# A change to a kernel

A Trainium2 kernel in raw Bass. Each change is traced through the code before it is run; then its result is given, and at the end why.

## The inputs

From the reference program:

~~~python
D_MODEL = 1024
BATCH = 1
SEQ = 512
DEPTH = 1
HEAD_DIM = 64
DIFF_HEADS = 4
DIFF_V_DIM = 2 * HEAD_DIM
DSA_HEADS = 4
DSA_LATENT = 128
DSA_V_DIM = 64
IDX_HEADS = 8
IDX_DIM = 32
DSA_TOPK_MAX = 256
MOBA_HEADS = 4
MOBA_BLOCK = 256
MOBA_TOPK_MAX = 3
N_BUCKETS = 32
MAX_DISTANCE = 128
N_BIAS_HEADS = DIFF_HEADS + DSA_HEADS + MOBA_HEADS
D_FF = 4 * D_MODEL
Q_BLOCK = 128
MOBA_Q_CHUNK = 32
EPS = 1e-6
A_Q = DIFF_HEADS * 2 * HEAD_DIM
A_K = DIFF_HEADS * 2 * HEAD_DIM
A_V = DIFF_HEADS * DIFF_V_DIM
B_Q = DSA_HEADS * DSA_LATENT
B_KV = DSA_LATENT
B_IQ = IDX_HEADS * IDX_DIM
B_IK = IDX_DIM
B_IW = IDX_HEADS
C_QKV = MOBA_HEADS * HEAD_DIM
G_COLS = 3 * D_MODEL
SPLIT_SIZES = (A_Q, A_K, A_V, B_Q, B_KV, B_IQ, B_IK, B_IW, C_QKV, C_QKV, C_QKV, G_COLS)
IN_COLS = A_Q + A_K + A_V + B_Q + B_KV + B_IQ + B_IK + B_IW + 3 * C_QKV + G_COLS
DEPTH_2 = 2
DEEPNORM_ALPHA = (2 * DEPTH_2) ** 0.25
DEEPNORM_BETA = (8 * DEPTH_2) ** -0.25
LN_EPS = 1e-5
CONV_CH = D_MODEL
def setup_inputs(seed=0):
    out = dict(first_inputs(seed))
    for name, value in second_inputs(seed + 1).items():
        if name != "x":
            out[name + "_2"] = value
    return out
def setup_inputs(seed=0):
    import zlib
    import numpy as np
    out = dict(_drawn_inputs(seed))
    spreads = {}
    factors = {'norm_mix': 4.771,
     'gate_b': 8.0,
     'diff_subln': 7.499,
     'dsa_kv_norm': 8.0,
     'norm_mlp': 3.163,
     'even_conv_b_2': 8.0,
     'even_conv_ln_g_2': 8.0,
     'even_conv_ln_b_2': 8.0,
     'even_ssm_conv_b_2': 8.0,
     'even_d_skip_2': 8.0,
     'even_ssm_norm_g_2': 8.0,
     'odd_head_norm_g_2': 8.0}
    for name, (base, spread) in spreads.items():
        noise = np.random.default_rng([zlib.crc32(name.encode()), seed]).standard_normal(out[name].shape)
        drawn = base * np.exp(spread * noise) if base else spread * noise
        out[name] = __import__('jax').numpy.asarray(drawn.astype(out[name].dtype))
    for name, factor in factors.items():
        out[name] = (out[name] * factor).astype(out[name].dtype)
    return out
~~~

## The kernel

This version passes the check below. Parts that the changes do not touch are left out, as marked.

~~~python
import math
from contextlib import ExitStack
import numpy as np
import concourse.bass as bass
from concourse import mybir
F32 = mybir.dt.float32
F32R = mybir.dt.float32r
ALU = mybir.AluOpType
ACT = mybir.ActivationFunctionType
AX = mybir.AxisListType
P = 128
D = 1024
S = 512
KC = D // P
NT = S // P
NEG = -1.0e30
TAKEN = -3.0e38
HEADS = 4
# ... lines 19 to 23 left out
FF = 4 * D
# ... lines 25 to 39 left out
XBC = D + 2 * 2 * 128
XBC_C = XBC // P
EV_VAL, EV_GATE, EV_Z, EV_XBC, EV_DT = 0, D, 2 * D, 3 * D, 3 * D + XBC
# ... lines 43 to 47 left out
WC = 128
RAW_SLOTS = 5
HIGH_SLOTS = 3
SPLIT_AHEAD = HIGH_SLOTS - 1
ARENA = 25728
# ... lines 53 to 58 stand in the diff
ADA_PLACES = tuple(4864 + 1024 * j for j in range(7)) + tuple(14848 + 1024 * j for j in range(6))
ADA_LATE = 40
STEPS = range(16)
XBC_ORDER = (0, 1, 2, 3, 8, 10, 4, 5, 6, 7, 9, 11)
XBC_FIRST = 10
# ... lines 64 to 86 left out
class Progress:
    def __init__(self, sem, name, known):
        self.sem, self.name, self.known = sem, name, known
        self.count, self.marks = 0, {}
    def up(self, *mark, by=1):
        self.count += by
        if mark:
            self.marks[mark] = self.count
        return by
    def at(self, *mark):
        return 1 if self.known is None else self.known[mark]
# ... lines 98 to 100 left out
    def wait_ge(self, progress, *mark):
        value = mark[0] if isinstance(mark[0], int) else progress.at(*mark)
        if value > self.seen.get(progress.name, 0):
            self.seen[progress.name] = value
            self.e.wait_ge(progress.sem, value)
class Ring:
    def __init__(self, name, bufs, rings, after=None):
        self.bufs, self.after, self.known = bufs, after, rings.known and rings.known[name]
        self.place, self.freed, self.n = {}, {}, 0
        self.holds, self.out, self.before = [None] * len(bufs), set(), {}
        self.progress = rings.progress
        rings.made[name] = self
    def until(self, i):
        if self.holds[i] is None:
            return self.after.ended(i) if self.after else (self.progress["pe"], 0)
        if self.known is None:
# ... lines 117 to 119 left out
    def ended(self, i):
        if self.known is None:
            return self.progress["pe"], 1
        key = self.known["holds"][i]
        if key is None:
# ... lines 125 to 129 left out
        self.before[key] = progress.name, count
        self.holds[i], self.place[key] = key, i
        self.out.add(i)
    def held(self, *key):
        if self.known is None:
# ... lines 135 to 139 left out
    def take(self, *key):
        while self.n % len(self.bufs) in self.out:
            self.n += 1
        i = self.n % len(self.bufs)
        self.n += 1
        freed = self.until(i)
        self.holds[i], self.place[key] = key, i
        return self.bufs[i], freed
    def of(self, *key):
        return self.bufs[0 if self.known is None else self.known["place"][key]]
    def free(self, progress, *key):
        self.freed[key] = progress.name, progress.count
# ... lines 152 to 159 left out
        self.name, self.m, self.dram, self.x, self.tokens = name, m, dram, x, tokens
        self.split, self.first, self.final, self.pair, self.apart = split, first, final, pair, apart
        self.out = out or (name, m)
        self.kc, self.cols = dram[0].shape[0] // P, sum(d.shape[1] for d in dram)
# ... lines 164 to 168 left out
def columns_of(name, w, c0, cols, x, tokens=S, lead=False):
    return [Unit(name, m, [w[:, c0 + m * P:c0 + (m + 1) * P]], x, tokens, pair=lead and m == 0) for m in range(cols // P)]
def in_parts(name, parts, groups):
    return [Unit(name, m, [w[:, m * P:(m + 1) * P]], x, first=p == 0, final=p == len(parts) - 1, out=(name, m),
                 apart=group == groups[-1])
            for group in groups for p, (w, x) in enumerate(parts) for m in group]
def plan(A):
    w_in, even, odd, e_out = A["w_in"][0], A["even_w_in_2"][0], A["odd_w_in_2"][0], A["even_w_out_2"][0]
    ada = [Unit("ada", m, [A["ada_w"][0][:, m * P:(m + 1) * P]], split=False) for m in range(48)]
    rest = iter(ada[16:ADA_LATE])
    plans = {"mod": [Unit("mod", 2 * k + h, [A["ada_w"][0][k * P:(k + 1) * P, h * D:(h + 1) * D]], split=False)
                     for k in range(KC) for h in range(2)]}
    project = (columns_of("av", w_in, COL_AV, 512, "X0", lead=True) + columns_of("aq", w_in, COL_AQ, 512, "X0")
               + columns_of("ak", w_in, COL_AK, 512, "X0"))
# ... lines 183 to 185 left out
    fill = iter(columns_of("cv", w_in, COL_CV, 256, "X0") + columns_of("bq", w_in, COL_BQ, 512, "X0")
                + columns_of("kv", w_in, COL_BKV, P, "X0") + columns_of("iq", w_in, COL_IQ, 256, "X0") + [ik, iw])
    for i in range(17):
        plans["diff", i] = [next(fill)] if i % 4 and i < 15 else []
        plans["diff", i] += [next(rest)] if i % 4 < 2 else []
    def branch(n, w, x):
        gates, outs = [], []
        for m in range(KC):
            c = COL_G + n * D + m * P
            gates.append(Unit("gate", n * KC + m, [w_in[:, c:c + P]], "X0"))
            outs.append(Unit("branch", n * KC + m, [w[:, m * P:(m + 1) * P]], x))
        return gates[:1] + [u for two in zip(gates[1:], outs) for u in two] + outs[-1:]
    fill = iter(columns_of("cq", w_in, COL_CQ, 256, "X0") + columns_of("ck", w_in, COL_CK, 256, "X0")
                + branch(0, A["w_br_a"][0], "ya"))
    for i in range(6):
        plans["index", i] = [next(fill), next(rest)]
    for i in range(17):
        plans["moba", i] = [u for u in (next(fill, None) if i % 4 or i in (8, 12) else None,) if u]
    fill = iter(branch(2, A["w_br_c"][0], "yc"))
    for i in range(17):
        plans["dsa", i] = [next(fill)] if i else []
        plans["dsa", i] += [next(rest)] if i % 4 < 2 else []
    assert not next(rest, None) and not next(fill, None)
    units = branch(1, A["w_br_b"][0], "yb")
    plans["b first"], plans["b second"], plans["b fill"] = units[:1], units[1:2], ada[ADA_LATE:ADA_LATE + 3]
    plans["branch b"] = []
    late = iter(ada[ADA_LATE + 3:])
    for u in units[2:]:
        plans["branch b"] += [u] + ([next(late)] if u.name == "branch" and u.m % KC < 5 else [])
    def before_norm(stage, units):
        plans[stage] = units[:-TAIL]
        plans[stage, "tail"] = units[-TAIL:]
    def after_norm(stage, units):
        plans[stage, "lead"] = units[:LEAD]
        return units[LEAD:]
    before_norm("w_o", columns_of("wo", A["w_o"][0], 0, D, "X1", lead=True))
    def mlp(stage, w1, w2, x):
        plans[stage, "ff1"] = after_norm((stage, "ff1"), columns_of(("ff1", stage), w1, 0, FF, x))
        parts = [(w2[i * D:(i + 1) * D, :], ("f", stage, i)) for i in range(4)]
        before_norm((stage, "ff2"), in_parts(("ff2", stage), parts, (range(4), range(4, KC - TAIL), range(KC - TAIL, KC))))
    mlp(0, A["w_ff1"][0], A["w_ff2"][0], "X2")
# ... lines 227 to 231 left out
    plans["ev gv"] = after_norm("ev", units)
    plans["ev gv"].insert(1, Unit("dt", 0, [even[:, EV_DT:EV_DT + SSM_HEADS]], "X3"))
    units = columns_of("xbc", even, EV_XBC, XBC, "X3")
    units = [units[m] for m in XBC_ORDER]
    plans["ev xbc"], plans["ev xbc end"] = units[:XBC_FIRST], units[XBC_FIRST:]
    def memory(li):
        m = ("mem", li)
        return iter([Step(("memory", li), k) for k in range(0, KC, 2)]
                    + columns_of(("mv", li), A["xa_w_v_2"][li], 0, D, m, MEM)
                    + columns_of(("mk", li), A["xa_w_k_2"][li], 0, D, m, MEM))
    zs, kv = iter(columns_of("z", even, EV_Z, D, "X3")), memory(0)
    for st in STEPS:
        plans["scan", st] = [next(zs)] if st % 2 else []
    yout = iter(columns_of("yout", e_out[D:2 * D, :], 0, D, "y2", lead=True))
    plans["y lead"] = [next(yout) for _ in range(3)]
    plans["gated"] = [next(kv) for _ in range(2)]
    plans["y out"] = []
    for n, u in enumerate(yout):
        plans["y out"] += [u] + [next(kv) for _ in range(2 if n < 1 else 1)]
    plans["conv wait"] = [next(kv) for _ in range(2)]
    for k in range(KC):
        plans["conv norm", k] = [next(kv) for _ in range(2 if k < 2 else 1)]
    assert not next(kv, None)
    before_norm((1, "out"), columns_of(("out", 1), e_out[0:D, :], 0, D, "X4", lead=True))
    def mixer_out(stage, units, kv):
        plans[stage, "out first"] = units[:LEAD]
        plans[stage, "out"] = []
        for u in units[LEAD:]:
            plans[stage, "out"].append(u)
            if u.m >= len(units) // 2:
                plans[stage, "out"].append(next(kv))
        for k in range(KC):
            plans[stage, "norm", k] = [next(kv)]
        plans[stage, "kv"] = list(kv)
# ... lines 266 to 278 stand in the diff
    plans["gla low"] = [Unit("low", 0, [odd[:, OD_LOW:OD_LOW + GLA_RANK]], "X7")]
    plans["gla first"] = [next(units)]
    for i in range(4):
        plans["gla gate", i] = [next(units)]
    assert not next(units, None)
    vs, gs = columns_of("ov", odd, OD_V, D, "X7"), iter(columns_of("og", odd, OD_G, D, "X7"))
    for i in range(4):
        plans["gla decay", i] = vs[2 * i:2 * i + 2]
    for t in range(NT):
        plans["gla att", t] = [next(gs)]
    for n in range(2 * NT):
        plans["gla scan", n] = [u for u in (next(gs, None),) if u]
    mixer_out(2, columns_of(("out", 2), A["odd_w_out_2"][0], 0, D, "X8"), memory(1))
    cross(2, 1, "X9")
    mlp(2, A["mlp_w1_2"][1], A["mlp_w2_2"][1], "X10")
    every = [u for stage in plans.values() for u in stage if isinstance(u, Unit)]
    for name, us in plans.items():
        if name[-1] == "lead":
            first = every.index(us[0])
            for j, u in enumerate(us):
                u.high, u.room = HIGH_SLOTS + j, every[first - TAIL - 1]
            us[-1].raw = RAW_SLOTS
    for j, u in enumerate(plans["mod"][:len(ADA_PLACES)]):
        u.raw = RAW_SLOTS + 1 + j
    raw_users, high_users, raws, highs = {}, {}, 0, 0
    for n, u in enumerate(every):
        u.n = n
        if u.raw is None:
            u.raw, raws = raws % RAW_SLOTS, raws + 1
        if u.split and u.high is None:
# ... lines 309 to 318 left out
def program(nc, A, out, schedule):
    ctx = ExitStack()
    with ctx:
# ... lines 322 to 324 left out
        def signal(name):
            known = None if schedule is None else schedule["marks"][name]
# ... lines 327 to 337 left out
        plans, units, unit_of = plan(A)
# ... lines 339 to 387 left out
        lin = Ring("lin", banks[0:4], rings)
        att = Ring("att", banks[4:8], rings)
        att3 = Ring("att3", banks[4:7], rings, after=att)
        att_out = Ring("att_out", banks[7:8], rings)
        att4 = Ring("att4", banks[4:8], rings)
        sq_rings = {}
        before = None
# ... lines 395 to 480 left out
        tiles = [(h, qt) for h in range(HEADS) for qt in range(NT)]
# ... lines 482 to 524 left out
        PT2, o = area(o, 2, 2, S)
        assert o <= O_XBC
        kT, o = area(-(-(O_XBC + KC * S) // 16) * 16, KC, MEM)
        vv, o = area(o, 2, D)
        O_MEM = o
# ... lines 530 to 535 stand in the diff
        pt_ring = [Ring(f"pt {li}", [PT2[:, j, :, :] for j in range(2)], rings) for li in range(2)]
        o = 0
        q_, o = area(o, 4, S)
        k_, o = area(o, 4, S)
        gv, o = area(o, NT, D)
# ... lines 541 to 556 left out
        ot, _ = area(0, NT, D)
        copied = {"aq": aq, "ak": ak, "bq": bq, "iq": iq, "cq": cq, "ck": ck, ("mk", 0): kT, ("mk", 1): kT,
                  ("xq", 0): qT, ("xq", 1): qT, "oq": q_, "ok": k_}
        TURNED = ("av", "cv", "iw", "dt", ("mv", 0), ("mv", 1), "ov")
        RESIDUAL = {"wo": "r0", ("ff2", 0): "r1"}
        DEEPNORM = {("out", 1): (1, 0), ("xo", 0): (1, 1), ("ff2", 1): (1, 2),
                    ("out", 2): (2, 0), ("xo", 1): (2, 1), ("ff2", 2): (2, 2)}
# ... lines 564 to 577 left out
        def splits_of():
# ... lines 579 to 585 left out
            for name, us in plans.items():
                if name[-1] == "lead":
                    for u, v in zip(units[us[0].n - TAIL:us[0].n], us):
                        to[u.n] = v.n
                    to[us[0].n] = us[-1].n + 2
                    to[us[1].n], to[us[2].n] = us[-1].n + 3, us[-1].n + 3
# ... lines 592 to 602 left out
        tap_slots |= {("y out", i): 0 if isinstance(u, Step) else (4 if i < 12 else 3) if u.name != "yout" else 2 if i < 3 else 5
                      for i, u in enumerate(out_items)}
# ... lines 605 to 611 left out
        def chunk_of(u, k):
# ... lines 613 to 625 left out
            return (mem_high[:, k, :], mem_low[:, k, :]) if u.x[0] == "mem" else (out_high[:, k, :], out_low[:, k, :])
        def sync_program(e):
            w = Once(e)
            e.dma_start(xin, A["x"][0].rearrange("(t p) n -> p t n", p=P)).then_inc(d_x.sem, d_x.up("x", by=16))
# ... lines 630 to 633 left out
            e.dma_start(lamb[0:BUCKETS, 0:12], A["rel_bias"]).then_inc(d_table.sem, d_table.up("table", by=16))
            e.dma_start(onehot, A["c_onehot"]).then_inc(d_onehot.sem, d_onehot.up("onehot", by=16))
# ... lines 636 to 658 left out
        def tensor_program(e):
            w = Once(e)
            turning = []
            def flush():
                while turning:
# ... lines 664 to 668 left out
                    for j in range(u.tokens // P):
# ... lines 670 to 678 left out
            def bank_of(u):
                if not u.first:
                    return lin.of(*u.out)
                b, freed = lin.take(*u.out)
                w.wait_ge(*freed)
                return b
            def half_bank(u, half):
                ring, key, cols = half_place(u, half)
                if not u.first or half and not u.apart:
                    return ring.of(*key)[:, cols]
                b, freed = ring.take(*key)
                w.wait_ge(*freed)
                return b[:, cols]
            def tail_products(u, half):
                b, hs = half_bank(u, half), HALVES[half]
                hi, lo = chunks(high_flat(u), u.kc, u.cols), chunks(flat(u, 1), u.kc, u.cols)
                if half and not u.apart:
                    w.wait_ge(dve, "h", stage_of(u), u.m, 0)
                for k in range(u.kc):
# ... lines 698 to 700 left out
                    e.matmul(b, hi[:, k, :], xh[:, hs], start=u.first and k == 0, stop=False)
# ... lines 702 to 704 left out
                    last = e.matmul(b, lo[:, k, :], xh[:, hs], start=False, stop=u.final and k == u.kc - 1)
                last.then_inc(pe.sem, pe.up(*(("unit", u.n) if half else ("half", u.n))))
            def lead_products(us, half, sums=None, sums_at=4):
                hs = HALVES[half]
                outs = [(lin.of(*u.out) if half else bank_of(u))[:, hs] for u in us]
                for k in range(KC):
                    for u, b in zip(us, outs):
                        hi, lo = chunks(high_flat(u), u.kc, u.cols), chunks(flat(u, 1), u.kc, u.cols)
# ... lines 713 to 720 left out
                lows = [(k, u, b) for k in range(KC) for u, b in zip(us, outs)]
                if us[0].room is None:
                    lows.sort(key=lambda v: v[1].n)
                for k, u, b in lows:
                    hi = chunks(high_flat(u), u.kc, u.cols)
# ... lines 726 to 748 left out
            def half_norm(st, tail, lead=None):
# ... lines 750 to 753 left out
                for u in tail[1:]:
                    tail_products(u, 1)
                if lead:
                    lead_products(lead, 0, lambda: half_sums(st, 1), 2)
# ... lines 758 to 766 stand in the diff
                        w.wait_ge(act, "high", u.n)
                        w.wait_ge(act, "xh", u.x, k)
                        e.matmul(b, hi[:, k, :], xh, start=u.first and k == 0, stop=False)
                        w.wait_ge(dve, "xl", u.x, k)
                        e.matmul(b, hi[:, k, :], xl, start=False, stop=False)
                        w.wait_ge(low_by[u.low], "low", u.n)
                        last = e.matmul(b, lo[:, k, :], xh, start=False, stop=u.final and k == u.kc - 1)
                        if k == u.kc - 1:
                            last.then_inc(pe.sem, pe.up("unit", u.n))
# ... lines 776 to 815 left out
            def run(stage):
                run_units(plans[stage])
            def run_units(steps):
                steps = list(steps)
                while steps:
# ... lines 821 to 831 left out
                    else:
                        group = [u, steps.pop(0)] if u.pair else [u]
                        products(group)
# ... lines 835 to 916 left out
            def weigh(key, b, v, first, final):
                w.wait_ge(act, "pt", *key, NT - 1)
# ... lines 919 to 922 left out
            def diff_out(h):
                b, freed = att.take("o", "a", h)
                w.wait_ge(*freed)
                w.wait_ge(act, "stored", "av", h)
# ... lines 927 to 967 left out
            def block_out(h):
# ... lines 969 to 971 left out
                w.wait_ge(act, "stored", "cv", 1)
# ... lines 973 to 1099 left out
            for st in STEPS:
# ... lines 1101 to 1106 left out
                if st == 0:
                    products(plans["scan", 1], 0)
# ... lines 1109 to 1119 left out
                if st:
                    products(plans["scan", st | 1], st % 2)
            rms_sums("g0", 4)
            lead = plans["y lead"]
            def group_products(k, low):
                for u in lead[:2]:
                    b = lin.of(*u.out) if k or low else bank_of(u)
                    hi, lo = chunks(high_flat(u), u.kc, u.cols), chunks(flat(u, 1), u.kc, u.cols)
# ... lines 1128 to 1151 left out
            products(lead[2:], 0)
            run("gated")
            products(lead[:2], 1)
            products(lead[2:], 1)
# ... lines 1156 to 1177 left out
            def cross_attention(stage):
                li = stage - 1
                def cross_begin(hd, qt):
                    b, freed = att4.take("x", li, hd, qt)
                    w.wait_ge(*freed)
                    w.wait_ge(act, ("xq", li), 2 * hd + 1)
                    w.wait_ge(act, ("mk", li), KC - 1)
                    for j in range(2):
                        last = e.matmul(b[:, 0:MEM], qT[:, 2 * hd + j, qt * P:(qt + 1) * P], kT[:, 2 * hd + j, :],
                                        start=j == 0, stop=j == 1)
                    last.then_inc(pe.sem, pe.up("x", li, hd, qt))
                def cross_end(hd, qt):
                    row = xa_ring[li].of(hd, qt)
                    b, freed = att4.take("xt", li, hd, qt)
                    w.wait_ge(*freed)
                    w.wait_ge(dve, "xp", li, hd, qt)
                    for kt in range(2):
# ... lines 1195 to 1224 stand in the diff
            run("gla first")
            for hd in range(4):
                b, freed = att4.take("gla gate", hd)
                w.wait_ge(*freed)
# ... lines 1229 to 1244 left out
            for t in range(NT):
# ... lines 1246 to 1248 left out
                w.wait_ge(dve, "kt", 1)
# ... lines 1250 to 1262 left out
            w.wait_ge(act, "stored", "ov", KC - 1)
            w.wait_ge(dve, "gla state", 0, 3)
            for t in range(NT):
                outs = []
                for z in range(2):
                    b, freed = att4.take("gla out", t, z)
                    w.wait_ge(*freed)
                    outs.append(b)
                for half in range(2):
# ... lines 1272 to 1274 left out
                    for j in range(8):
                        hd, vh = j // 2, j % 2
                        c0 = (j % 4) * P + half * GLA_C
                        dst = outs[j // 4][:, c0:c0 + GLA_C]
# ... lines 1279 to 1299 left out
            lead_products(plans[2, "out first"], 0, lambda: head_sums(att4, 3), 1)
            lead_products(plans[2, "out first"], 1)
# ... lines 1302 to 1317 left out
        def scalar_program(e):
# ... lines 1319 to 1324 left out
            def round_ahead(n):
                while rounded[0] <= split_to[n]:
                    u = units[rounded[0]]
                    rounded[0] += 1
                    if u.split:
                        w.wait_ge(d_raw[u.raw], "unit", u.n)
                        if u.room:
                            w.wait_ge(pe, "unit", u.room.n)
                        if u.high_before:
                            w.wait_ge(pe, "unit", u.high_before.n)
                        e.activation(high_flat(u), flat(u, 0), ACT.Copy).then_inc(act.sem, act.up("high", u.n))
            def flush():
                while turned:
# ... lines 1338 to 1340 left out
                    cols = slice(u.m * P, (u.m + 1) * P)
# ... lines 1342 to 1347 left out
                    elif u.name == "cv":
                        w.wait_ge(pool, "cv zero")
                        for par in range(2):
                            h = slice(par * DH, (par + 1) * DH)
                            e.activation(cv[:, :, 2 * u.m + par, h], src[:, :, h], ACT.Copy).then_inc(
                                act.sem, act.up("stored", u.name, u.m))
                    else:
                        dst = {"av": av, "ov": gv}.get(u.name, vv)
                        e.activation(dst[:, :, cols], src, ACT.Copy).then_inc(act.sem, act.up("stored", u.name, u.m))
                    att_now[0].free(act, "turn", u.name, u.m)
            def high_part(o, i, source, k, *marks):
                for progress, *mark in marks:
                    w.wait_ge(progress, *mark)
                e.activation(o, i, ACT.Copy).then_inc(act.sem, act.up("xh", source, k))
# ... lines 1362 to 1383 left out
            def moments(st, half):
                hs = HALVES[half]
                if st in BLOCK_NORMS:
                    b = att4.of("m", st, half)[:, 0:HALF]
                    w.wait_ge(pe, "m", st, half)
                    e.activation(mean[:, hs], b, ACT.Copy, scale=1.0 / D).then_inc(act.sem, act.up("mean", st, half))
                    w.wait_ge(pe, "q", st, half)
                    e.activation(msq[:, hs], b, ACT.Square, scale=1.0 / D).then_inc(act.sem, act.up("msq", st, half))
                    att4.free(act, "m", st, half)
            def root(st, half):
# ... lines 1394 to 1398 left out
                else:
                    o = stat[:, 0, hs]
                    w.wait_ge(pe, "q", st, half)
                    e.activation(o, att4.of("q", st, half)[:, 0:HALF], ACT.Ln, bias=eps_t[:, 0:1], scale=1.0 / D).then_inc(
# ... lines 1403 to 1444 left out
            def evacuate(u):
# ... lines 1446 to 1504 left out
                elif name == "og":
# ... lines 1506 to 1508 left out
                    else:
                        w.wait_ge(dve, "kt", 1)
# ... lines 1511 to 1542 left out
            def run(stage):
                run_steps(plans[stage])
            e.dma_start(const[:, :], A["c_square"]).then_inc(d_const.sem, d_const.up("const", by=16))
# ... lines 1546 to 1807 left out
            for st in STEPS:
# ... lines 1809 to 1811 left out
                if st == STEPS[-2]:
                    round_ahead(plans["scan", st + 1][0].n)
# ... lines 1814 to 1819 left out
                if st == STEPS[-4]:
                    round_ahead(plans["scan", st + 1][0].n)
# ... lines 1822 to 1831 left out
            round_ahead(plans["y lead"][0].n)
# ... lines 1833 to 1875 left out
            def layer_bias(st):
                def bias(k):
                    w.wait_ge(dve, "xl", NORMED[st], k)
                    e.activation(hT[:, k, :], hT[:, k, :], ACT.Identity, bias=ln_b(st, k)).then_inc(
                        act.sem, act.up("hb", st, k))
                return bias
            def layer_biases(st):
                def biases(n):
                    for k in ((0, 1, 2), (3, 4, 5), (6, 7))[n]:
                        layer_bias(st)(k)
# ... lines 1886 to 1891 left out
            def cross_attention(stage):
                li = stage - 1
                def cross_begin(hd, qt):
                    row, freed = xa_ring[li].take(hd, qt)
                    st = st_ring.of("x", li, hd, qt)
                    b = att4.of("x", li, hd, qt)
                    w.wait_ge(*freed)
                    w.wait_ge(dve, "xmax", li, hd, qt)
                    e.activation(row, b[:, 0:MEM], ACT.Exp, bias=st[:, 1:2], scale=256 ** -0.5, accum_out=st[:, 2:3]).then_inc(
                        act.sem, act.up("xexp", li, hd, qt))
                    att4.free(act, "x", li, hd, qt)
                def cross_end(hd, qt):
                    if qt == 0:
                        _, freed = pt_ring[li].take(hd)
                        w.wait_ge(*freed)
                    w.wait_ge(pe, "xt", li, hd, qt)
# ... lines 1908 to 1931 stand in the diff
            run(("gla", "lead"))
            run("gla low")
            run("gla first")
            for hd in range(4):
# ... lines 1936 to 1945 left out
            for i in range(2):
                w.wait_ge(act, "gate ln", i)
                w.wait_ge(dve, "left", i)
# ... lines 1949 to 1965 left out
            for t in range(NT):
                w.wait_ge(pe, "ke", t)
                w.wait_ge(dve, "kt", 1)
# ... lines 1969 to 2004 left out
            for n in range(2 * NT):
# ... lines 2006 to 2008 left out
                if n == 4:
                    round_ahead(plans[2, "out first"][0].n)
# ... lines 2011 to 2019 left out
            run((2, "out first"))
# ... lines 2021 to 2043 left out
        def vector_program(e):
# ... lines 2045 to 2048 left out
            def lower_ahead(n):
                while lowered[0] <= split_to[n]:
                    u = units[lowered[0]]
                    lowered[0] += 1
                    if u.split and u.low == "dve":
                        w.wait_ge(d_raw[u.raw], "unit", u.n)
                        w.wait_ge(act, "high", u.n)
                        e.tensor_tensor(flat(u, 1), flat(u, 0), high_flat(u).bitcast(F32), ALU.subtract).then_inc(
                            dve.sem, dve.up("low", u.n))
            def low_part(o, i, high, source, k):
                w.wait_ge(act, "xh", source, k)
                e.tensor_tensor(o, i, high.bitcast(F32), ALU.subtract).then_inc(dve.sem, dve.up("xl", source, k))
# ... lines 2061 to 2068 left out
            def residual(u, half=None):
                name, m, st = u.name, u.m, stage_of(u)
                hs = slice(0, S) if half is None else HALVES[half]
                ring, key, cols = (lin, u.out, hs) if half is None else half_place(u, half)
# ... lines 2073 to 2154 left out
            def long_tap(m, t):
                o = conv_bank[m % 2][:, :]
                if t == 1:
                    w.wait_ge(act, "first", m)
# ... lines 2159 to 2168 left out
            def evacuate(u):
# ... lines 2170 to 2206 left out
                elif name == "xbc":
                    tap = lambda j: column("even_ssm_conv_w_2", j * XBC_C + m)
                    r, more = raw_ring.of(m), list(slot_taps.get(("xbc", m), ()))
                    w.wait_ge(act, "short first", m)
# ... lines 2211 to 2283 left out
            def run(stage):
                run_steps(plans[stage])
# ... lines 2286 to 2328 left out
            e.tensor_tensor(mod, b[:, 16:32], mod, ALU.add).then_inc(dve.sem, dve.up("mod part"))
# ... lines 2330 to 2332 left out
            w.wait_ge(dve, "mod part")
# ... lines 2334 to 2786 left out
            def norm_of(st, src, g, fill, finish):
                b1, b2 = att_now[0].of("m", st), att_now[0].of("q", st)
                w.wait_ge(pe, "m", st)
                e.tensor_scalar(mean, b1[:, :], 1.0 / D, None, ALU.mult).then_inc(dve.sem, dve.up("mean", st))
# ... lines 2791 to 2795 left out
                e.scalar_tensor_tensor(out=rstd, in0=b2[:, :], scalar=1.0 / D, in1=msq, op0=ALU.mult, op1=ALU.subtract).then_inc(
# ... lines 2797 to 2852 left out
            def cross_attention(stage):
                li = stage - 1
                def cross_begin(hd, qt):
                    b = att4.of("x", li, hd, qt)
                    row = xa_ring[li].of(hd, qt)
                    st, freed = st_ring.take("x", li, hd, qt)
                    w.wait_ge(*freed)
                    w.wait_ge(pe, "x", li, hd, qt)
                    e.tensor_reduce(st[:, 0:1], b[:, 0:MEM], AX.X, ALU.max, negate=True).then_inc(dve.sem, dve.up())
                    w.wait_ge(dve, dve.count)
                    e.tensor_scalar(st[:, 1:2], st[:, 0:1], 256 ** -0.5, None, ALU.mult).then_inc(
                        dve.sem, dve.up("xmax", li, hd, qt))
                    w.wait_ge(act, "xexp", li, hd, qt)
                    e.reciprocal(st[:, 3:4], st[:, 2:3]).then_inc(dve.sem, dve.up())
# ... lines 2867 to 2890 stand in the diff
            run("gla low")
            half_gain = columns("odd_head_norm_g_2", 0, 2)
            e.tensor_scalar(half_gain, half_gain, 0.5, None, ALU.mult).then_inc(dve.sem, dve.up("half gain"))
            e.memset(SG[:, 0, :, :], 0.0).then_inc(dve.sem, dve.up("gla state", 0, 3))
            for hd in range(3):
                dve.marks["gla state", 0, hd] = dve.count
            run("gla first")
# ... lines 2898 to 2915 left out
            for i in range(2):
                w.wait_ge(dve, "one plus", i)
                e.scalar_tensor_tensor(out=exps[:, i, :, :], in0=sums_[:, i, :, :], scalar=-1.0, in1=exps[:, i, :, :],
                                       op0=ALU.add, op1=ALU.subtract).then_inc(dve.sem, dve.up("left", i))
# ... lines 2920 to 2922 left out
            for i in range(2):
                w.wait_ge(dve, "left", i)
                w.wait_ge(act, "one over", i)
                e.tensor_tensor(exps[:, i, :, :], exps[:, i, :, :], sums_[:, i, :, :], ALU.mult).then_inc(dve.sem, dve.up("left over", i))
            for i in range(2):
                w.wait_ge(dve, "left over", i)
# ... lines 2929 to 2941 left out
            for i in range(2):
# ... lines 2943 to 2953 left out
                                       op0=ALU.mult, op1=ALU.mult).then_inc(dve.sem, dve.up("qt", i))
# ... lines 2955 to 2958 left out
                e.tensor_tensor(k_[:, two, :], k_[:, two, :], shrunk[:, i, :, :], ALU.mult).then_inc(dve.sem, dve.up("kt", i))
# ... lines 2960 to 3044 left out
        def gpsimd_program(e):
            w = Once(e)
            lowered = [0]
            def lower_ahead(n):
                while lowered[0] <= split_to[n]:
                    u = units[lowered[0]]
                    lowered[0] += 1
                    if u.split and u.low == "pool":
                        w.wait_ge(d_raw[u.raw], "unit", u.n)
                        w.wait_ge(act, "high", u.n)
                        e.tensor_tensor(flat(u, 1), flat(u, 0), high_flat(u).bitcast(F32), ALU.subtract).then_inc(
                            pool.sem, pool.up("low", u.n))
# ... lines 3057 to 3108 left out
            def run(stage):
                run_steps(plans[stage])
            e.memset(packs, 0.0).then_inc(pool.sem, pool.up("packs zero"))
            e.dma_start(dl, A["diff_lambda"].rearrange("a b c -> a (b c)").to_broadcast([P, 256])).then_inc(
                d_lam.sem, d_lam.up("lam", by=16))
            w.wait_ge(act, "strip", STRIP_PARTS[1][0])
            e.dma_start(A["strip"], strip).then_inc(d_strip.sem, d_strip.up("strip", by=16))
            w.wait_ge(d_strip, "strip")
            for h in range(12):
                if h >= NT:
                    w.wait_ge(pe, "flip", h - NT)
                e.dma_start(flips[h % NT], bass.AP(A["strip"].tensor, h * 640, [[1, P], [1, S]])).then_inc(
# ... lines 3121 to 3127 left out
            for h in range(4):
                e.dma_start(wuv[:, h, (h % 2) * DH:(h % 2) * DH + DH], A["dsa_w_uv"][0, h]).then_inc(
# ... lines 3130 to 3138 left out
            run("b first")
# ... lines 3140 to 3144 left out
            for j, name in enumerate(("even_dt_bias_2", "even_a_log_2", "even_d_skip_2")):
                e.dma_start(prm[:, j, :], A[name].to_broadcast([P, 16])).then_inc(d_prm.sem, d_prm.up("all", by=16))
# ... lines 3147 to 3167 left out
            for i, u in enumerate(plans["ev gv"]):
# ... lines 3169 to 3201 left out
            for st in STEPS:
# ... lines 3203 to 3209 left out
                if st == STEPS[-4]:
                    lower_ahead(plans["scan", st + 1][0].n)
                run(("scan", st))
                conv_inputs("scan", st)
            def load_memory(li):
                e.dma_start(mem, A["mem_2"][0].rearrange("(t p) n -> p t n", p=P)).then_inc(d_mem[li].sem, d_mem[li].up("mem", by=16))
            w.wait_ge(pe, "y", STEPS[-1])
            load_memory(0)
            lower_ahead(plans["y lead"][0].n)
            for i, u in enumerate(out_items):
                if not isinstance(u, Step):
                    lower_ahead(u.n)
# ... lines 3222 to 3229 stand in the diff
                run((stage, "ff1"))
                run((stage, "ff2"))
                block_norm((stage, 2), plans[(stage, "ff2"), "tail"])
# ... lines 3233 to 3238 stand in the diff
            run(("gla", "lead"))
            run("gla low")
            run("gla first")
            for i in range(4):
                run(("gla gate", i))
# ... lines 3244 to 3261 left out
            run((2, "out first"))
# ... lines 3263 to 3286 left out
_INS = ['x', 'c', 'rel_bias', 'ada_w', 'ada_b', 'norm_mix', 'w_in', 'gate_b', 'diff_lambda', 'diff_subln',
# ... lines 3288 to 3291 left out
        'odd_w_out_2', 'xa_w_q_2', 'xa_w_k_2', 'xa_w_v_2', 'xa_w_o_2', 'mlp_w1_2', 'mlp_w2_2', 'ln_g_2', 'ln_b_2']
def kernel(**inputs):
# ... lines 3294 to 3298 left out
    def described(schedule):
        nc = bacc.Bacc("TRN2", target_bir_lowering=False, num_devices=1)
        A = {key[3:]: nc.dram_tensor(key, a.shape, mybir.dt.from_np(a.dtype), kind="ExternalInput").ap()
             for key, a in arrays.items()}
        A["strip"] = nc.dram_tensor("strip", (12, 640), F32, kind="Internal").ap()
        out = nc.dram_tensor("out", (1, S, D), F32, kind="ExternalOutput").ap()
        return nc, program(nc, A, out, schedule)
# ... lines 3306 to 3308 left out
~~~

## The check

Each version is built for the chip and then run in the instruction-level simulator with its race detector on. The run must end, and the outputs must be finite and agree with the reference within bounds. A version can fail by a data race, a semaphore race, a deadlock, NaN or inf, wrong values, a read of memory that it has not written, or a refusal by the build. The simulator fills memory that was never written with NaN and refuses most reads of bytes that still belong to an earlier tile. The race detector takes semaphore waits and drains, with what follows from them, as order. Queue order serves between TensorE's matmuls and transposes, except in the row-tile case below; on another engine it does not order a compute instruction's write after an earlier compute instruction's read, whatever the distance. It also counts as data races, when nothing orders them, two engines on one PSUM bank and 32-partition quadrant, reads included; two matmuls from different row tiles of one tiling mode into one bank and quadrant; and two Pool instructions in which different Q7 cores both read or both write the same 16 partitions, the cores being counted from each operand's start partition. A wait on an engine's compute instruction covers its earlier compute instructions. Most reads of SBUF or PSUM bytes last written under another tensor's name are refused, padding included.

## Change 1, to the kernel above

~~~diff
--- before.py
+++ after.py
@@ -53,6 +53,7 @@
 HALF = S // 2
 HALVES = (slice(0, HALF), slice(HALF, S))
 TAIL = LEAD = 3
+Q_PLACES = {1: (2, 5, 8, 10), 2: (1, 3, 5, 8, 10)}
 OUT_ORDER = [(t + j, half) for t in (0, 2) for half in range(2) for j in range(2)]
 O_LEAD = 8192
 MOD_ROWS = (2, 3)
@@ -266,13 +267,15 @@
     def cross(stage, li, x):
         qs = columns_of(("xq", li), A["xa_w_q_2"][li], 0, D, x)
         if stage == 1:
-            left = iter(after_norm((stage, "q"), qs))
-        else:
-            plans[stage, "q"] = qs[:2]
-            left = iter(qs[2:])
-        for i in range(17):
-            plans[stage, "att", i] = [u for u in (next(left, None) if i % 2 == 0 or i >= 12 else None,) if u]
-        before_norm((stage, "o"), columns_of(("xo", li), A["xa_w_o_2"][li], 0, D, ("o", li), lead=True))
+            qs = after_norm((stage, "q"), qs)
+        n = len(qs) - len(Q_PLACES[stage])
+        plans[stage, "q"] = qs[:n]
+        left = iter(qs[n:])
+        for i in range(16):
+            plans[stage, "att", i] = [next(left)] if i in Q_PLACES[stage] else []
+        xo = columns_of(("xo", li), A["xa_w_o_2"][li], 0, D, ("o", li))
+        plans[stage, "o first"] = xo[:3]
+        before_norm((stage, "o"), xo[3:])
     cross(1, 0, "X5")
     mlp(1, A["mlp_w1_2"][0], A["mlp_w2_2"][0], "X6")
     units = iter(after_norm("gla", columns_of("oq", odd, OD_Q, 512, "X7") + columns_of("ok", odd, OD_K, 512, "X7")))
@@ -530,6 +533,7 @@
         mem_high, o = area(o, KC, MEM, r=True)
         mem_low, o = area(o, KC, MEM, r=True)
         mem, o = area(o, 2, D)
+        weighed = lambda hd: att4 if hd == HEADS - 1 else lin
         out_high = area(0, KC, S, r=True)[0]
         out_low = area(O_MEM, KC, S, r=True)[0]
         xa_ring = [Ring(f"xa {li}", [ws2[:, j, :] for j in range(4)], rings) for li in range(2)]
@@ -758,9 +762,11 @@
                     lead_products(lead, 1)
                 else:
                     half_sums(st, 1)
-            def products(us, part=None):
-                outs = [(lin.of(*u.out) if part == 1 else bank_of(u))[0:u.cols, 0:u.tokens] for u in us]
-                for k in range(us[0].kc) if part is None else range(part * KC // 2, (part + 1) * KC // 2):
+            def products(us, part=None, ks=None):
+                if ks is None:
+                    ks = range(us[0].kc) if part is None else range(part * KC // 2, (part + 1) * KC // 2)
+                outs = [(lin.of(*u.out) if ks[0] else bank_of(u))[0:u.cols, 0:u.tokens] for u in us]
+                for k in ks:
                     for u, b in zip(us, outs):
                         hi, lo = chunks(high_flat(u), u.kc, u.cols), chunks(flat(u, 1), u.kc, u.cols)
                         xh, xl = chunk_of(u, k)
@@ -1195,30 +1201,40 @@
                         last = e.transpose(b[:, kt * P:(kt + 1) * P], row[:, kt * P:(kt + 1) * P], ident)
                     last.then_inc(pe.sem, pe.up("xt", li, hd, qt))
                     xa_ring[li].free(pe, hd, qt)
-                    if qt == NT - 1:
-                        pt = pt_ring[li].of(hd)
-                        w.wait_ge(act, "xpt", li, hd, qt)
-                        w.wait_ge(act, "stored", ("mv", li), KC - 1)
-                        for m in (2 * hd, 2 * hd + 1):
-                            b, freed = lin.take("xv", li, m)
-                            w.wait_ge(*freed)
-                            for kt in range(2):
-                                last = e.matmul(b[:, :], vv[:, kt, m * P:(m + 1) * P], pt[:, kt, :], start=kt == 0, stop=kt == 1)
-                            last.then_inc(pe.sem, pe.up("xv", li, m))
-                        pt_ring[li].free(pe, hd)
-                for i, tile in enumerate(tiles):
-                    cross_begin(*tile)
-                    run((stage, "att", i))
-                    if i:
-                        cross_end(*tiles[i - 1])
-                run((stage, "att", 16))
-                cross_end(*tiles[-1])
+                def cross_weigh(hd):
+                    pt = pt_ring[li].of(hd)
+                    w.wait_ge(act, "xpt", li, hd, NT - 1)
+                    w.wait_ge(act, "stored", ("mv", li), KC - 1)
+                    for m in (2 * hd, 2 * hd + 1):
+                        b, freed = weighed(hd).take("xv", li, m)
+                        w.wait_ge(*freed)
+                        for kt in range(2):
+                            last = e.matmul(b[:, :], vv[:, kt, m * P:(m + 1) * P], pt[:, kt, :], start=kt == 0, stop=kt == 1)
+                        last.then_inc(pe.sem, pe.up("xv", li, m))
+                    pt_ring[li].free(pe, hd)
+                first = plans[stage, "o first"]
+                for i in range(18):
+                    if i < 16:
+                        cross_begin(*tiles[i])
+                        run((stage, "att", i))
+                    if i % 4 == 2 and i > 2:
+                        cross_weigh((i - 6) // 4)
+                    if 12 <= i < 17:
+                        products(first[:2], ks=(i - 12,))
+                    if i > 1:
+                        cross_end(*tiles[i - 2])
+                products(first[:2], ks=(5,))
+                cross_weigh(HEADS - 1)
+                products(first[2:], ks=range(6))
+                products(first[:2], ks=(6, 7))
+                products(first[2:], ks=(6, 7))
                 run((stage, "o"))
                 half_norm((stage, 1), plans[(stage, "o"), "tail"], plans[(stage, "ff1"), "lead"])
                 run((stage, "ff1"))
                 run((stage, "ff2"))
             run((1, "out"))
             half_norm((1, 0), plans[(1, "out"), "tail"], plans[(1, "q"), "lead"])
+            run((1, "q"))
             cross_attention(1)
             half_norm((1, 2), plans[(1, "ff2"), "tail"], plans["gla", "lead"])
             run("gla low")
@@ -1908,24 +1924,30 @@
                     copy(pt_ring[li].of(hd)[:, :, qt * P:(qt + 1) * P],
                          att4.of("xt", li, hd, qt)[:, 0:MEM].rearrange("p (a b) -> p a b", a=2), "xpt", li, hd, qt)
                     att4.free(act, "xt", li, hd, qt)
-                    if qt == NT - 1:
-                        for m in (2 * hd, 2 * hd + 1):
-                            high_part(out_high[:, m, :], lin.of("xv", li, m)[:, :], ("o", li), m, (pe, "xv", li, m))
-                for i, tile in enumerate(tiles):
-                    cross_begin(*tile)
-                    run((stage, "att", i))
-                    if i:
-                        cross_end(*tiles[i - 1])
-                    if stage == 1 and i >= KC:
-                        layer_bias((1, 0))(i - KC)
-                run((stage, "att", 16))
-                cross_end(*tiles[-1])
+                def cross_high(hd):
+                    for m in (2 * hd, 2 * hd + 1):
+                        high_part(out_high[:, m, :], weighed(hd).of("xv", li, m)[:, :], ("o", li), m, (pe, "xv", li, m))
+                for i in range(18):
+                    if i < 16:
+                        cross_begin(*tiles[i])
+                        run((stage, "att", i))
+                    if i == 14:
+                        round_ahead(plans[stage, "o first"][0].n)
+                    if i % 4 == 2 and i > 2:
+                        cross_high((i - 6) // 4)
+                    if i > 1:
+                        cross_end(*tiles[i - 2])
+                    if stage == 1 and 3 <= i < 3 + KC:
+                        layer_bias((1, 0))(i - 3)
+                cross_high(HEADS - 1)
+                run((stage, "o first"))
                 run((stage, "o"))
                 half_norm((stage, 1), plans[(stage, "o"), "tail"], plans[(stage, "ff1"), "lead"], layer_high((stage, 1)))
                 mlp(stage, layer_bias((stage, 1)))
             run((1, "out"))
             half_norm((1, 0), plans[(1, "out"), "tail"], plans[(1, "q"), "lead"], layer_high((1, 0)))
             run(((1, "q"), "lead"))
+            run((1, "q"))
             cross_attention(1)
             half_norm((1, 2), plans[(1, "ff2"), "tail"], plans["gla", "lead"], layer_high((1, 2)))
             biases = layer_biases((1, 2))
@@ -2867,24 +2889,26 @@
                     w.wait_ge(dve, dve.count)
                     e.tensor_scalar(row, row, st[:, 3:4], None, ALU.mult).then_inc(dve.sem, dve.up("xp", li, hd, qt))
                     st_ring.free(dve, "x", li, hd, qt)
-                def cross_end(hd, qt):
-                    if qt == NT - 1:
-                        for m in (2 * hd, 2 * hd + 1):
-                            low_part(out_low[:, m, :], lin.of("xv", li, m)[:, :], out_high[:, m, :], ("o", li), m)
-                            lin.free(dve, "xv", li, m)
+                def cross_low(hd):
+                    for m in (2 * hd, 2 * hd + 1):
+                        low_part(out_low[:, m, :], weighed(hd).of("xv", li, m)[:, :], out_high[:, m, :], ("o", li), m)
+                        weighed(hd).free(dve, "xv", li, m)
                 for i, tile in enumerate(tiles):
                     cross_begin(*tile)
                     run((stage, "att", i))
-                    if i:
-                        cross_end(*tiles[i - 1])
-                run((stage, "att", 16))
-                cross_end(*tiles[-1])
+                    if i == 14:
+                        lower_ahead(plans[stage, "o first"][0].n)
+                    if i % 4 == 2 and i > 2:
+                        cross_low((i - 6) // 4)
+                cross_low(HEADS - 1)
+                run((stage, "o first"))
                 run((stage, "o"))
                 block_norm((stage, 1), plans[(stage, "o"), "tail"], plans[(stage, "ff1"), "lead"])
                 mlp(stage)
             run((1, "out"))
             block_norm((1, 0), plans[(1, "out"), "tail"], plans[(1, "q"), "lead"])
             run(((1, "q"), "lead"))
+            run((1, "q"))
             cross_attention(1)
             block_norm((1, 2), plans[(1, "ff2"), "tail"], plans["gla", "lead"])
             run(("gla", "lead"))
@@ -3222,8 +3246,9 @@
                 conv_inputs("y out", i)
             conv_inputs("conv wait")
             def cross_attention(stage):
-                for i in range(17):
+                for i in range(16):
                     run((stage, "att", i))
+                run((stage, "o first"))
                 run((stage, "o"))
                 block_norm((stage, 1), plans[(stage, "o"), "tail"])
                 run(((stage, "ff1"), "lead"))
@@ -3233,6 +3258,7 @@
             run((1, "out"))
             block_norm((1, 0), plans[(1, "out"), "tail"])
             run(((1, "q"), "lead"))
+            run((1, "q"))
             cross_attention(1)
             w.wait_ge(pe, *unit_mark(("ff2", 1), KC - 1))
             e.dma_start(wg2[0:GLA_RANK, :], A["odd_w_gate2_2"][0]).then_inc(d_wg2.sem, d_wg2.up("wg2", by=16))
~~~

### Trace

1. The hunks, in the diff's order.
 - `Q_PLACES` is a new constant of attention trips per stage.
 - `cross` (plan): query units move into `plans[stage, "q"]` and a few trips. `xo` loses `lead=True`, and its first three units become `plans[stage, "o first"]`.
 - `weighed`: PSUM ring `att4` for head 3, `lin` for heads 0 to 2.
 - `products` gains `ks`, and takes a bank when `ks[0]` is 0.
 - Tensor cross: the transposes lag two trips, `cross_weigh` is split off, and three output units are interleaved (rings `lin`, `att4`, `xa`, `pt`). `run((1, "q"))` is added.
 - Scalar cross: `cross_high`, a `round_ahead`, and `layer_bias` moved to trips 3 to 10.
 - Vector cross: `cross_low` and a `lower_ahead`.
 - Pool: 16 trips, then `o first`; `run((1, "q"))` is added.

2. Plan counts. `columns_of(("xq", li), ..., 0, D, x)` gives 1024/128 = 8 units.
 - Stage 1: `after_norm` removes `LEAD` = 3 (units 0 to 2). `n` = 5 - 4 = 1, so `q` holds unit 3, and units 4, 5, 6, 7 stand at trips 2, 5, 8, 10.
 - Stage 2: `n` = 8 - 5 = 3, so `q` holds units 0 to 2, and units 3 to 7 stand at 1, 3, 5, 8, 10.
 - No `next(left)` runs dry. `xo` has 8 units: 3 in `o first`, 2 in `o`, 3 in its tail.

3. Are the queries there in time? `cross_begin` waits `w.wait_ge(act, ("xq", li), 2 * hd + 1)`. Head 1 starts at trip 4 and needs unit 3: it is in `q` for stage 1 and at trip 1 for stage 2. Head 2 starts at trip 8 and needs unit 5, which stands at trip 5 in both. Head 3 starts at 12 and needs unit 7, at trip 10. This closes.

4. Trips on the tensor queue.
 - Trip 0 begins tile 0. Trip 2 begins tile 2 and ends tile 0; its `i > 2` keeps `cross_weigh` out.
 - Trip 6: `cross_weigh(0)` waits for `"xpt", li, 0, 3`. Tile 3 was ended by the tensor queue at trip 5, and the scalar queue copies it at its own trip 5.
 - Trip 10 weighs head 1 and trip 14 weighs head 2. Trips 16 and 17 end tiles 14 and 15. Then head 3 is weighed.

5. Do the `att4` slots allow two tiles in flight? With slot numbers relative to the first take, the order is x0, x1, x2, xt0, x3, xt1, x4, xt2, on slots 0, 1, 2, 3, 0, 1, 2, 3. x3 needs x0 freed by its exponential, which the scalar queue issues at trip 0. xt1 needs x1 freed, and x4 needs x2 freed, both issued by trip 2. The depth is enough. The `xa` ring has 4 rows, and x4's row waits for xt0, which the tensor queue issued at trip 2. This closes.

6. `pt_ring` has two places. Head 2 takes its place when the scalar queue ends tile 8 at trip 10, and needs head 0's `pt_ring[li].free(pe, hd)`, which stands in `cross_weigh(0)` at trip 6. Head 3 takes at trip 14 and needs head 1 weighed at trip 10. This closes.

7. Are the `o first` operands ready?
 - `products(first[:2], ks=(i - 12,))` runs chunk 0 at trip 12 up to chunk 4 at trip 16. Chunks 0 to 3 belong to heads 0 and 1, whose high and low parts stand at trips 6 and 10. Chunks 4 and 5 belong to head 2, at trip 14.
 - The wait `w.wait_ge(act, "high", u.n)` at trip 12 precedes the scalar queue's `round_ahead` at trip 14. Whether the weights of `first[0]` and `first[1]` were rounded at the trip 10 unit depends on `split_to`, whose lines are left out. `SPLIT_AHEAD = HIGH_SLOTS - 1` = 2 suggests so, but this stays undecided.

8. Now the `lin` banks. `lin = Ring("lin", banks[0:4], rings)` has four. `take` goes round: `i = self.n % len(self.bufs)`, then `self.n += 1`. It skips only members of `self.out`, never a bank merely because it is busy. The takes from trip 12 on, with b as the first place:
 - trip 12: `products(first[:2], ks=(0,))` has `ks[0]` = 0, so `bank_of` takes b for `first[0]` and b+1 for `first[1]`;
 - trip 13: none, as `Q_PLACES` ends at 10;
 - trip 14: `cross_weigh(2)`; `weighed(2)` is `lin`, since 2 is not `HEADS - 1`; it takes b+2 and b+3 for xv 4 and 5;
 - trips 15 to 17: chunks 3 and 4 use `lin.of`, with no take;
 - after the loop: chunk 5 uses `lin.of`, and `cross_weigh(3)` takes from `att4`;
 - `products(first[2:], ks=range(6))`: `ks[0]` = 0, so `bank_of(first[2])` takes b+4, which modulo 4 is b.

9. Is bank b free by then? It still holds `first[0]`, with chunks 0 to 5 added. `take` returns `self.until(i)`, and `bank_of` does `w.wait_ge(*freed)` on the release of that holder. The release follows the evacuation of the finished unit. The unit's mark is set only under `if k == u.kc - 1:`, by `last.then_inc(pe.sem, pe.up("unit", u.n))`, with k = 7.

10. Where is k = 7 of `first[0]` issued? It is in `products(first[:2], ks=(6, 7))`, the line after `products(first[2:], ks=range(6))` on the same tensor queue. So the tensor queue waits for the release of bank b, the releasing engine waits for unit `first[0]`, and that unit's last matmul stands behind the waiting instruction. This is a cycle. The Trainium skill describes LDWEIGHTS being pulled ahead, while MATMULs stay in program order, so no reordering breaks it.

11. Can a left-out line undo this? The body of `until` past `self.known is None` is left out, but the `freed` records and `bank_of`'s wait show its purpose. `self.out` could only remove banks from the round, making the wrap earlier. If the wait did not hold, `start=u.first and k == 0` would overwrite the partial sum of `first[0]`, so no reading makes the take harmless. The counts are the same in stage 2.

12. The remaining places.
 - xv 6 and 7 in `att4` follow xt14 and xt15, which the scalar queue frees at trips 16 and 17; `cross_high(3)` comes after. The vector queue frees them in `cross_low(HEADS - 1)`. This closes.
 - `cross_high(2)` at trip 14 waits `pe, "xv"`, issued at the same tensor trip. This closes.
 - `layer_bias` at trips 3 to 10 covers k = 0 to 7 and waits `dve, "xl"`. The order against the other users of `hT` is not decided by the printed lines.

13. Weighing. The certain fault is the fifth take on a four-bank ring while the first holder is unfinished. It is met in stage 1 on every schedule, because it is a matter of program order on one queue. The rounding question of step 7 would also end as a hang if it failed. The forecast is a deadlock at the bank wait of the third `o first` unit.

Verdict before the run: it deadlocks (chance of passing: 5 in 100).

### Result

The version deadlocked.

~~~text
DeadlockException: Deadlock detected!
simulate(): machine quiescent with 43 timeline(s) still parked — deadlock:
  core 0 I-10054: parked on SemWait { wait: SyncWait { sync_type: semaphore, id: 102, ant_name: Some("s_dve"), wait_mode: sem_ge_imm, wait_value: Some(1649), wait_reg: None }, receive_overhead_ns: 35 }
  core 0 I-17792: parked on SemWait { wait: SyncWait { sync_type: semaphore, id: 102, ant_name: Some("s_dve"), wait_mode: sem_ge_imm, wait_value: Some(1647), wait_reg: None }, receive_overhead_ns: 29 }
~~~

## Trying a fix

Steps 8 to 10 found it. The printed message is consistent: likely tensor awaits the release of `first[0]` at `s_dve` 1647, and Pool the residual of `first[1]` at 1649. Head 2's two `lin` takes cause the wrap; placing them in `att4` leaves `first[2]` a bank and keeps the interleaving.

~~~diff
--- before.py
+++ after.py
@@ -534,5 +534,5 @@
         mem_low, o = area(o, KC, MEM, r=True)
         mem, o = area(o, 2, D)
-        weighed = lambda hd: att4 if hd == HEADS - 1 else lin
+        weighed = lambda hd: att4 if hd >= HEADS - 2 else lin
         out_high = area(0, KC, S, r=True)[0]
         out_low = area(O_MEM, KC, S, r=True)[0]
~~~

From trip 12 on, `lin` gives b, b+1 and b+2 to the three units; b+2 last held xv 2, released at trip 10. In `att4`, xv 4 and 5 follow xt10 and x13, freed by trip 13. xt13 and xt14 then wait for `cross_low(2)`, which needs nothing from tensor trip 15. The remaining risk lies in left-out splitting lines and in later faults that the deadlock hid. Chance of passing: 71 in 100.

The patched version passed the check.

The pass confirms that the third unit's take, after the loop, no longer wraps onto an open unit, in either stage; the patched version was not run on a chip. It cures the fault and keeps the interleaving. It gives up two `att4` places: the transposes of tiles 13 and 14 now wait for head 2's low parts. Which engine owned each printed wait was guessed from left-out lines, and the pass does not settle it.

## Why change 1 failed

The rule comes from the code. `take` gives the next bank in the round whether or not its holder is finished, and `bank_of` waits for that holder's release; a unit's mark comes only with its last chunk.

Before the change, `products` had no `ks`, and the printed cross attention issued no output unit between its trips, so no partial sum of one stood open across head 2's takes.

A chip running the failing program would also hang (not run), since the Trainium skill's page on debugging hangs lists an unsatisfiable set of semaphore waits as a cause.

The trace in hindsight. The forecast of a deadlock was right, and by the real cause; steps 8 to 10 decided it.

Step 7 left open, on left-out lines, whether the first units were rounded by trip 12. The patched version keeps those lines and runs to the end, so that was no hang. Step 12's `layer_bias` order against other users of `hT` was open too, and the same pass raised no complaint in the simulator. Step 11 inferred the body of `until` from its use; the deadlock and the pass agree with it. Step 9's release by the evacuation also rests on unseen lines. Step 12 names the wrong holders before xv 6 and 7 in `att4`: by the round of four their places were last held by x15 and xt13, not by xt14 and xt15. The scalar queue frees both at trip 15, so these takes still close.

To carry over. When a change leaves accumulations open across other work, count the takes from their round-robin PSUM ring until the units finish. A take that wraps onto an open unit's bank, ahead of that unit's last matmul on the same queue, can never be granted.
